# A change to a kernel

A Trainium2 kernel in raw Bass. Each change is traced through the code before it is run; then its result is given, and at the end why.

## The inputs

From the reference program:

~~~python
D_MODEL = 1024
BATCH = 1
SEQ = 512
DEPTH = 1
N_Q_HEADS = 16
N_KV_HEADS = 4
HEAD_DIM = 64
WINDOW = 128
ATTN_BLOCK = 128
ROPE_THETA = 500000.0
ROPE_DIM = HEAD_DIM // 4
HGRN_HEADS = 8
HGRN_DK = 128
HGRN_DV = 128
HGRN_CHUNK = 64
D_FF = 2816
ATTN_WIDTH = N_Q_HEADS * HEAD_DIM
KV_WIDTH = N_KV_HEADS * HEAD_DIM
HGRN_KWIDTH = HGRN_HEADS * HGRN_DK
HGRN_VWIDTH = HGRN_HEADS * HGRN_DV
IN_WIDTHS = (ATTN_WIDTH, KV_WIDTH, KV_WIDTH, HGRN_KWIDTH, HGRN_KWIDTH, HGRN_VWIDTH, HGRN_VWIDTH, D_MODEL, D_MODEL)
D_IN = sum(IN_WIDTHS)
DEEPNORM_ALPHA = (2 * DEPTH) ** 0.25
DEEPNORM_BETA = (8 * DEPTH) ** -0.25
LN_EPS = 1e-5
RMS_EPS = 1e-6
NEG_INF = -1e30
_first_inputs = first_inputs
_narrow_inputs = first_inputs
MIX_WIDTH = D_MODEL // 2
N_BRANCH = 4
EPS = 1e-6
RWKV_HEAD_DIM = 64
RWKV_HEADS = MIX_WIDTH // RWKV_HEAD_DIM
RWKV_DECAY_LORA = 64
RWKV_A_LORA = 64
RWKV_G_LORA = 128
RWKV_DECAY_SCALE = 0.6065306597
RWKV_GN_EPS = 64e-5
GLA_HEADS = 4
GLA_DV = MIX_WIDTH
def setup_inputs(seed=0):
    out = dict(first_inputs(seed))
    for name, value in second_inputs(seed + 1).items():
        if name != "x":
            out[name + "_2"] = value
    for name, value in third_inputs(seed + 2).items():
        if name != "x":
            out[name + "_3"] = value
    return out
def setup_inputs(seed=0):
    import zlib
    import numpy as np
    out = dict(_drawn_inputs(seed))
    spreads = {}
    factors = {'mlstm_i_bias_2': 200.0,
     'gm_ln_g_3': 25.336,
     'gm_ln_b_3': 27.659,
     'gm_b_s_3': 25.994,
     'fox_b_f_3': 46.544,
     'final_norm_g_3': 21.509,
     'ffn_norm_g_3': 3.215,
     'ffn_conv_b_3': 3.1,
     'fox_w_qkvf_3': 8.0,
     'fox_w_o_3': 8.0}
    for name, (base, spread) in spreads.items():
        noise = np.random.default_rng([zlib.crc32(name.encode()), seed]).standard_normal(out[name].shape)
        drawn = base * np.exp(spread * noise) if base else spread * noise
        out[name] = __import__('jax').numpy.asarray(drawn.astype(out[name].dtype))
    for name, factor in factors.items():
        out[name] = (out[name] * factor).astype(out[name].dtype)
    return out
~~~

## The kernel

This version passes the check below. Parts that the changes do not touch are left out, as marked.

~~~python
from contextlib import ExitStack
import numpy as np
import concourse.bass as bass
from concourse import mybir
F32 = mybir.dt.float32
F32R = mybir.dt.float32r
ACT = mybir.ActivationFunctionType
ALU = mybir.AluOpType
AX_X = mybir.AxisListType.X
P = 128
S = 512
TT = S // P
# ... lines 13 to 16 left out
CHUNK = 64
# ... lines 18 to 44 left out
        block = (s // (2 * half)) == (t // (2 * half))
# ... lines 46 to 90 left out
    def sb(self, name, shape, dtype=F32):
# ... lines 92 to 94 left out
    def sem(self, name):
        self.sems.append(self.stack.enter_context(self.nc.semaphore(f"{self.name}_{name}")))
        return self.sems[-1]
class InOrder:
    def __init__(self, eng, sem):
        self.eng, self.sem, self.base, self.n = eng, sem, 0, 0
# ... lines 101 to 107 left out
class Steps:
    def __init__(self, sem, names):
        self.sem, self.names = sem, names.split()
        assert len(set(self.names)) == len(self.names)
    def wait(self, eng, name, r=0):
        eng.wait_ge(self.sem, r * len(self.names) + self.names.index(name) + 1)
    def wait_round(self, eng, r):
        eng.wait_ge(self.sem, r * len(self.names))
    def done(self, ins, name):
        assert name in self.names
        ins.then_inc(self.sem, 1)
# ... lines 119 to 158 left out
    def __init__(self, make, name, shape, of=None):
        self.hi, self.lo = of or (make(f"{name}_hi", shape, F32R), make(f"{name}_lo", shape, F32R))
        self.value = self.hi.bitcast(F32) if hasattr(self.hi, "bitcast") else self.hi[:].bitcast(F32)
# ... lines 162 to 164 left out
    def comes(self, sem, base, step=1):
        self.ready = sem, base, step
    def wait(self, eng, k):
        if self.ready:
            sem, base, step = self.ready
            eng.wait_ge(sem, base + step * (k + 1))
class Feed:
    def __init__(self, st, cols, per, slots):
        self.per, self.slots = per, slots
        self.raw = st.sb("w_raw", [P, slots, cols])
        self.hi, self.lo = st.sb("w_hi", [P, slots, cols], F32R), st.sb("w_lo", [P, slots, cols], F32R)
        self.hi_value = self.hi[:, :, :].bitcast(F32)
        self.landed = [st.sem(f"w_landed{j}") for j in range(slots)]
        self.rounded, self.parted, self.used = st.sem("w_rounded"), st.sem("w_parted"), st.sem("w_used")
# ... lines 179 to 184 left out
        cols = source.shape[-1]
# ... lines 186 to 192 left out
    def rest(self, dve, r, m, cols):
        s, slot = self.at(r, m)
        dve.wait_ge(self.rounded, s + 1)
        dve.tensor_tensor(self.lo[:, slot, 0:cols], self.raw[:, slot, 0:cols], self.hi_value[:, slot, 0:cols],
                          ALU.subtract).then_inc(self.parted, 1)
# ... lines 198 to 241 left out
    def scalar(self, act, r, m):
        self.move(act, r, m)
        self.round_next(act, r, m)
# ... lines 245 to 261 left out
def attention(c, name, x, w_d, y, spans, group, qb=None, kb=None, vb=None, sinks=None, forget=None, rope=False):
# ... lines 263 to 266 left out
    with Stage(nc, name) as st:
# ... lines 268 to 278 left out
        vturned, zeroed, parted, outed, turned, q_ready, k_ready, v_ready = (
            st.sem(n) for n in ("vturned", "zeroed", "parted", "outed", "turned", "q_ready", "k_ready", "v_ready"))
        scored, maxed, exped, normed, transposed, copied, weighed, stored, chain, achain, rows_made, rows_here, picked = (
            st.sem(n) for n in ("scored", "maxed", "exped", "normed", "transposed", "copied", "weighed", "stored",
                                "chain", "achain", "rows_made", "rows_here", "picked"))
# ... lines 284 to 290 left out
        with nc.Block() as block:
            @block.sync
            def _(sp):
                rounds(sp, pairs, lambda r, first: ahead.sync(sp, r, first))
                ahead.sync_end(sp)
# ... lines 296 to 365 left out
            def _(act):
# ... lines 367 to 370 left out
                def body(p, first, last_round):
# ... lines 372 to 393 left out
                    def exps(u):
# ... lines 395 to 517 left out
def linear_recurrence(c, name, x, w_d, heads, y, kind, norm_g, qb=None, fb=None, vb=None, ogb=None, lb=None,
                      small=None, fup_d=None):
    nc = c.nc
    gla = kind == "gla"
    with Stage(nc, name) as st:
# ... lines 523 to 534 left out
        steps = Steps(st.sem("steps"),
                      "activated gated logged summed decays folded scored kcopied updated "
                      "states mixed squared meaned rooted stored")
# ... lines 538 to 545 left out
        with nc.Block() as block:
            @block.sync
            def _(sp):
                def body(h, first):
                    if gla:
                        if not first:
                            sp.wait_ge(fup_used, h)
                        sp.dma_start(fup[:, :], fup_d[h]).then_inc(fup_landed, 16)
                    ahead.sync(sp, h, first)
                rounds(sp, heads, body)
                ahead.sync_end(sp)
            @block.tensor
            def _(pe):
# ... lines 559 to 564 left out
                def body(h, first, last_round):
# ... lines 566 to 585 left out
                    for n in range(1, NC):
                        cols = slice(n * CHUNK, (n + 1) * CHUNK)
# ... lines 588 to 598 left out
            def _(act):
# ... lines 600 to 605 left out
                def body(h, first, last_round):
# ... lines 607 to 631 left out
                    for half in range(2):
                        rows = slice(64 * half, 64 * half + 64)
# ... lines 634 to 704 left out
                    steps.done(dve.tensor_tensor(y.lo[:, h, :], g[:, :], y.value[:, h, :], ALU.subtract), "stored")
# ... lines 706 to 708 left out
def causal_conv(dve, q, out, pad, taps, weight, bias, done=None):
    q(dve.tensor_scalar(out, pad[:, 0:S], weight(0), bias, ALU.mult, ALU.add))
    for i in range(1, taps):
        last = dve.scalar_tensor_tensor(out, pad[:, i:i + S], weight(i), out, ALU.mult, ALU.add)
# ... lines 713 to 720 left out
    def done(self, ins, name):
        ins.then_inc(self.sems[name], 1)
    def wait(self, eng, name, r, i=None):
        i = self.per[name] - 1 if i is None else i
        eng.wait_ge(self.sems[name], r * self.per[name] + i + 1)
def rwkv(c, name, x, w_d, up_d, y, lora, keep, kept):
    nc = c.nc
    with Stage(nc, name) as st:
# ... lines 729 to 740 left out
        steps = LEVELS - 1
# ... lines 742 to 755 left out
        with nc.Block() as block:
            @block.sync
            def _(sp):
                def body(p, first):
                    ahead.sync(sp, p, first)
                    if not first:
                        ev.wait(sp, "lora_up", p - 1)
                    sp.dma_start(up[:, :, :], up_d[p]).then_inc(landed, 16)
                rounds(sp, 4, body)
                sp.dma_start(kept, keep).then_inc(stowed, 16)
                ahead.sync_end(sp)
                sp.wait_ge(stowed, 16)
            @block.tensor
            def _(pe):
                ahead.tensor_start(pe)
                def body(p, first, last_round):
# ... lines 772 to 806 left out
                    for i in range(steps):
# ... lines 808 to 821 left out
                        if i in making and not last_round:
                            piece, half = making[i]
# ... lines 824 to 870 left out
                    for n in range(1, NC):
                        cols = slice(n * CHUNK, (n + 1) * CHUNK)
# ... lines 873 to 885 left out
            def _(act):
# ... lines 887 to 891 left out
                def body(p, first, last_round):
# ... lines 893 to 910 left out
                    for dst, n in ((bt, 1), (kt, 2)):
                        for half in range(2):
                            rows = heads[half]
# ... lines 914 to 1052 left out
                    ev.done(dve.tensor_tensor(y.lo[:, p, :], kn[:, :], y.value[:, p, :], ALU.subtract), "stored")
                rounds3(dve, 4, body, q)
class Flow:
    RAW, SLOTS, BANKS = 2, 3, 6
    def __init__(self, c, st):
        self.c, self.st = c, st
        self.raw = st.sb("w_raw", [P, self.RAW, D])
        self.hi, self.lo = st.sb("w_hi", [P, self.SLOTS, D], F32R), st.sb("w_lo", [P, self.SLOTS, D], F32R)
# ... lines 1061 to 1063 left out
        self.rounded, self.parted, self.used, self.done = (st.sem(n) for n in ("rounded", "parted", "used", "done"))
# ... lines 1065 to 1074 left out
    def round(self, act, s):
        if s >= len(self.sources):
            return
        cols = self.sources[s].shape[-1]
# ... lines 1079 to 1082 left out
    def rest(self, dve, s):
        if s >= len(self.sources):
            return
        cols = self.sources[s].shape[-1]
        dve.wait_ge(self.rounded, s + 1)
        dve.tensor_tensor(self.lo[:, s % self.SLOTS, 0:cols], self.raw[:, s % self.RAW, 0:cols],
                          self.hi_value[:, s % self.SLOTS, 0:cols], ALU.subtract).then_inc(self.parted, 1)
# ... lines 1090 to 1113 left out
class Linear:
# ... lines 1115 to 1118 left out
        self.pieces, self.banks, self.freed, self.ends = [], [], [], []
        for t, pieces in enumerate(tiles):
# ... lines 1121 to 1130 left out
    def sem(self, name):
        return self.flow.st.sem(f"{self.name}_{name}")
    def acc(self, t, bank=0):
        return self.flow.acc[:, self.banks[t][bank], :]
    def tensor(self, pe, after=None):
        seen = set()
        def piece(s, t, p, ks):
# ... lines 1138 to 1152 left out
    def scalar(self, act):
        for s, t, p in self.pieces:
            if s + 1 == self.ends[t]:
                self.act_epilogue(act, t)
            self.flow.round(act, s + self.flow.SLOTS)
# ... lines 1158 to 1191 left out
        self.padded, self.tapped, self.convolved, self.gated = (self.sem(n) for n in ("padded", "tapped", "convolved", "gated"))
# ... lines 1193 to 1202 left out
    def scalar(self, act):
        for s, t, p in self.pieces:
            gate = self.gate[:, self.parity(t), :]
            if p.bank == 0:
                self.tap(act, t, 0)
            else:
                act.wait_ge(self.convolved, t + 1)
                act.activation(gate, gate, ACT.Silu).then_inc(self.gated, 1)
                if len(self.taps) > 1:
                    self.tap(act, t, 1)
            self.flow.round(act, s + self.flow.SLOTS)
# ... lines 1214 to 1237 left out
class Merge(Linear):
# ... lines 1239 to 1246 left out
    def act_epilogue(self, act, t):
        self.wait_made(act, t)
        before = self.first + t - t % 2
# ... lines 1250 to 1274 left out
        self.squared, self.summed = self.sem("squared"), self.sem("summed")
# ... lines 1276 to 1291 left out
class LayerNorm:
    def __init__(self, flow, name, before, x, rs, small, g, b, pair=None, squares=None, sq=None):
        self.flow, self.name, self.before, self.x, self.pair, self.rs, self.small = flow, name, before, x, pair, rs, small
# ... lines 1295 to 1299 left out
        self.stated, self.msq, self.varied, self.rooted, self.centred, self.scaled, self.normed, self.hid, self.squared, self.summed = (
            flow.st.sem(f"{name}_{n}") for n in
            ("stated", "msq", "varied", "rooted", "centred", "scaled", "normed", "hid", "squared", "summed"))
# ... lines 1303 to 1346 left out
    def rest(self, dve, k):
        if self.pair is not None:
            dve.wait_ge(self.hid, k + 1)
            dve.tensor_tensor(self.pair.lo[:, k, :], self.x[:, k, :], self.pair.value[:, k, :],
                              ALU.subtract).then_inc(self.flow.done, 1)
        elif k:
            dve.wait_ge(self.squared, k + 1)
            if k >= 2:
                dve.wait_ge(self.summed, k - 1)
            dve.tensor_tensor(self.squares[:, :], self.squares[:, :], self.sq[:, k % 2, :], ALU.add).then_inc(self.summed, 1)
# ... lines 1357 to 1361 left out
        self.made, self.hid, self.squared, self.summed = (self.sem(n) for n in ("made", "hid", "squared", "summed"))
# ... lines 1363 to 1404 left out
    def __init__(self, flow, name, before, squares, rs, count, width=D):
        self.flow, self.before, self.squares, self.rs, self.count, self.width = flow, before, squares, rs, count, width
        self.stated, self.varied, self.rooted = (flow.st.sem(f"{name}_{n}") for n in ("stated", "varied", "rooted"))
# ... lines 1408 to 1411 left out
    def scalar(self, act, q):
        act.preload_act_table_set("natural_log_exp_and_others")
        act.wait_ge(self.varied, 1)
        q(act.activation(self.rs[:, :], self.rs[:, :], ACT.Ln))
        act.activation(self.rs[:, :], self.rs[:, :], ACT.Exp, scale=-0.5).then_inc(self.rooted, 1)
# ... lines 1417 to 1422 left out
        self.flow, self.before, self.r1, self.rs = flow, before, r1, rs
        self.stated, self.varied, self.rooted, self.ready = (
            flow.st.sem(f"{name}_{n}") for n in ("stated", "varied", "rooted", "ready"))
# ... lines 1426 to 1430 left out
    def scalar(self, act, q):
        act.preload_act_table_set("natural_log_exp_and_others")
        for n, out in enumerate((self.r1, self.rs)):
            act.wait_ge(self.varied, n + 1)
            q(act.activation(out[:, :], out[:, :], ACT.Ln))
            act.activation(out[:, :], out[:, :], ACT.Exp, scale=-0.5).then_inc(self.rooted, 1)
# ... lines 1437 to 1447 left out
class Normalise:
# ... lines 1449 to 1454 left out
    def scalar(self, act):
        for k in range(self.n):
            act.wait_ge(self.scaled, k + 1)
            act.activation(self.pair.hi[:, k, :], self.tmp[:, k % 2, :], ACT.Copy, scale=self.g(k)).then_inc(self.hid, 1)
    def rest(self, dve, k):
        dve.wait_ge(self.hid, k + 1)
        dve.scalar_tensor_tensor(self.pair.lo[:, k, :], self.tmp[:, k % 2, :], self.g(k), self.pair.value[:, k, :], ALU.mult,
                                 ALU.subtract).then_inc(self.flow.done, 1)
# ... lines 1463 to 1490 left out
        self.hid, self.parted = flow.st.sem(f"{name}_hid"), flow.st.sem(f"{name}_parted")
        pair.comes(self.parted, 0)
    def scalar(self, act, k):
        act.wait_ge(self.landed[k // 2], 16)
        act.activation(self.pair.hi[:, k, :], self.x[:, k, :], ACT.Copy).then_inc(self.hid, 1)
# ... lines 1496 to 1501 left out
        self.flow, self.x, self.rs, self.column, self.v, self.rows = flow, x, rs, column, v, rows
# ... lines 1503 to 1527 left out
    def tensor(self, pe, after=None):
# ... lines 1529 to 1570 left out
class Gate:
    GROUPS, PER = 8, 2
    def __init__(self, flow, name, v, rows, u, ws, bs, wsum, shift, mean, rstd, mixed, pair):
        self.flow, self.v, self.rows, self.u, self.ws, self.bs = flow, v, rows, u, ws, bs
        self.wsum, self.shift, self.mean, self.rstd, self.mixed, self.pair = wsum, shift, mean, rstd, mixed, pair
# ... lines 1576 to 1586 left out
        self.landed, self.varied, self.rooted, self.ready, self.masked, self.summed, self.made, self.gated, self.hid = (
            st.sem(f"{name}_{n}") for n in
            ("landed", "varied", "rooted", "ready", "masked", "summed", "made", "gated", "hid"))
# ... lines 1590 to 1621 left out
    def scalar(self, act, q):
        act.preload_act_table_set("natural_log_exp_and_others")
        act.wait_ge(self.varied, 1)
        q(act.activation(self.rstd[:, :, :], self.rstd[:, :, :], ACT.Ln))
        act.activation(self.rstd[:, :, :], self.rstd[:, :, :], ACT.Exp, scale=-0.5).then_inc(self.rooted, 1)
        for m in range(self.n):
            act.wait_ge(self.gated, m + 1)
            act.activation(self.pair.hi[:, m, :], self.mixed[:, m % 2, :], ACT.Copy).then_inc(self.hid, 1)
    def rest(self, dve, m):
        dve.wait_ge(self.hid, m + 1)
        dve.tensor_tensor(self.pair.lo[:, m, :], self.mixed[:, m % 2, :], self.pair.value[:, m, :],
                          ALU.subtract).then_inc(self.flow.done, 1)
    def vector(self, dve, q):
# ... lines 1635 to 1645 left out
        for m in range(self.n):
# ... lines 1647 to 1651 left out
            mixed = self.mixed[:, m % 2, :]
# ... lines 1653 to 1659 left out
class Squares:
    def __init__(self, flow, name, x, n, squares, sq):
        self.x, self.n, self.squares, self.sq = x, n, squares, sq
        self.squared, self.summed = flow.st.sem(f"{name}_squared"), flow.st.sem(f"{name}_summed")
    def scalar(self, act):
        for k in range(self.n):
            if k >= 3:
                act.wait_ge(self.summed, k - 2)
            act.activation(self.sq[:, k % 2, :] if k else self.squares[:, :], self.x[:, k, :], ACT.Square).then_inc(self.squared, 1)
    def vector(self, dve):
        for k in range(1, self.n):
            dve.wait_ge(self.squared, k + 1)
# ... lines 1672 to 1702 left out
class Side:
    RAW, SLOTS = 2, 4
    def __init__(self, c, st, banks, more):
        self.c, self.st, self.banks, self.more = c, st, banks, more
        self.landed = [st.sem(f"landed{j}") for j in range(self.RAW)]
        self.rounded, self.parted, self.used, self.moved, self.gathered = (
            st.sem(n) for n in ("rounded", "parted", "used", "moved", "gathered"))
        self.pieces, self.free, self.n_moved, self.n_gathered, self.gates = [], [], 0, 0, []
# ... lines 1711 to 1713 left out
        self.raw = st.sb("w_raw", [P, self.RAW, D])
        slots = lambda t: [t[:, n, :] for n in range(2)]
        self.hi = slots(st.sb("w_hi", [P, 2, D], F32R)) + slots(self.more[0])
        self.lo = slots(st.sb("w_lo", [P, 2, D], F32R)) + slots(self.more[1])
# ... lines 1718 to 1736 left out
    def sync(self, sp):
        for s, (_, _, source, _, _, _) in enumerate(self.pieces):
            if s >= self.RAW:
                sp.wait_ge(self.parted, s - self.RAW + 1)
            sp.dma_start(self.raw[:, s % self.RAW, 0:source.shape[-1]], source).then_inc(self.landed[s % self.RAW], 16)
    def tensor(self, pe, steps):
        for _ in range(steps):
# ... lines 1744 to 1748 left out
            if k == 0:
                pe.wait_ge(self.parted, s + 1)
# ... lines 1751 to 1753 left out
            for n, (w, v) in enumerate(((self.hi, x.hi), (self.hi, x.lo), (self.lo, x.hi))):
# ... lines 1755 to 1759 left out
    def round(self, act, s):
        if s < len(self.pieces):
            cols = self.pieces[s][2].shape[-1]
            act.wait_ge(self.landed[s % self.RAW], 16 * (s // self.RAW + 1))
# ... lines 1764 to 1781 stand in the diff
            bank = self.banks[s % 2]
            if kind != "sum":
# ... lines 1784 to 1792 left out
            self.round(act, s + self.SLOTS)
        self.at_act = min(self.at_act + n, len(self.pieces))
    def vector(self, dve, q, n):
        for s in range(self.at_dve, min(self.at_dve + n, len(self.pieces))):
            kind, _, _, _, out, _ = self.pieces[s]
            if kind == "sum":
                gate, gate_here, t, to, so_far = out
                dve.wait_ge(self.used, s + 1)
                dve.wait_ge(self.moved, gate_here)
                if so_far is None:
                    dve.tensor_tensor(to[:, t, :], gate, self.banks[s % 2], ALU.mult).then_inc(self.gathered, 1)
# ... lines 1804 to 1810 stand in the diff
def evenly(n, shares, i):
    return n * (i + 1) // shares - n * i // shares
class Branch:
    HEADS = 4
    def __init__(self, side, name, low, y):
        self.side, self.c, self.name, self.low, self.y = side, side.c, name, low, y
        self.inputs, self.beside = [], []
    def sem(self, name):
        return self.side.st.sem(f"{self.name}_{name}")
    def ask(self, x, w_d, outs):
        self.inputs.append([self.side.input(x, w_d[:, m, :], out) for m, out in enumerate(outs)])
    def steps_beside(self, h):
        first, last = self.beside[h]
        return sum(kt for _, _, _, kt, _, _ in self.side.pieces[first:last])
class Lanes:
# ... lines 1826 to 1849 left out
    def scalar(self, act, q, b):
        c, pre, u = self.c, self.pre, self.u
        act.activation(pre[:, 0, :], self.low[:, 0, :], ACT.Identity, bias=c.col("lane_b", 0)).then_inc(self.biased, 1)
        act.activation(pre[:, 2, :], self.low[:, 0, :], ACT.Identity, bias=c.col("lane_b", 2)).then_inc(self.biased, 1)
        act.wait_ge(self.moved, 1)
        act.activation(pre[:, 1, :], b[0][:, :], ACT.Identity, bias=c.col("lane_b", 1)).then_inc(self.biased, 1)
        act.wait_ge(self.biased, 3)
        act.preload_act_table_set("natural_log_exp_and_others")
        q(act.activation(u[:, :, :], pre[:, 1:3, :], ACT.Abs))
        q(act.activation(u[:, :, :], u[:, :, :], ACT.Exp, scale=-1.0))
        act.activation(u[:, :, :], u[:, :, :], ACT.Ln, bias=1.0).then_inc(self.soft, 1)
        act.activation(self.rate[:, :], c.col("lane_b", 3), ACT.Exp).then_inc(self.rated, 1)
    def vector(self, dve, q):
# ... lines 1863 to 1874 left out
        dve.tensor_tensor(pre[:, 0, :], pre[:, 0, :], u[:, 0, :], ALU.subtract).then_inc(self.laned, 1)
# ... lines 1876 to 1897 left out
class Gla(Branch):
    def __init__(self, side, name, low, y, sb, inbox):
# ... lines 1900 to 1907 left out
        self.steps = Steps(self.sem("steps"), "activated gated logged summed decays folded scored kcopied updated "
                                              "states mixed squared meaned rooted stored")
        y.comes(self.steps.sem, 0, len(self.steps.names))
    def sync(self, sp, fup_d):
        sp.dma_start(self.fup[:, :, :], fup_d.rearrange("h p f -> p h f")).then_inc(self.fup_landed, 16)
    def tensor(self, pe, b):
        c, side, steps = self.c, self.side, self.steps
        box, qd, kinv, kend, kt, v, a, state = self.box, self.qd, self.kinv, self.kend, self.kt, self.v, self.a, self.state
        pe.wait_ge(self.fup_landed, 16)
        for h in range(self.HEADS):
# ... lines 1918 to 1941 left out
            for m in range(1, NC):
                cols = slice(m * CHUNK, (m + 1) * CHUNK)
# ... lines 1944 to 1946 left out
            steps.wait(pe, "squared", h)
            steps.done(pe.matmul(b[3][:, :], c.tab("ones"), self.u[:, :], start=True, stop=True), "meaned")
            side.tensor(pe, n - 42)
    def scalar(self, act, q, b):
        c, side, steps = self.c, self.side, self.steps
# ... lines 1952 to 1954 left out
        for h in range(self.HEADS):
# ... lines 1956 to 1958 left out
            if h:
                steps.wait(act, "stored", h - 1)
# ... lines 1961 to 1971 left out
            steps.wait(act, "scored", h)
            q(act.activation(v[:, :, :], b[5][:, :].rearrange(by_tile, t=TT), ACT.Copy))
            for half in range(2):
                rows = slice(64 * half, 64 * half + 64)
# ... lines 1976 to 1980 left out
            steps.wait(act, "mixed", h)
            steps.done(act.activation(u[:, :], b[2][:, :], ACT.Square), "squared")
            share(2)
            steps.wait(act, "meaned", h)
# ... lines 1985 to 1990 left out
    def vector(self, dve, q, b, then):
        c, side, steps, y = self.c, self.side, self.steps, self.y
# ... lines 1993 to 1995 left out
        for h in range(self.HEADS):
            first, last_ = self.beside[h]
            share = lambda i: side.vector(dve, q, (2, 2, 0, 4)[i])
            steps.wait(dve, "activated", h)
# ... lines 2000 to 2014 left out
            steps.wait(dve, "scored", h)
# ... lines 2016 to 2027 left out
            if h == self.HEADS - 1:
                then.start(dve, q)
            steps.wait(dve, "rooted", h)
            q(dve.scalar_tensor_tensor(g[:, :], g[:, :], c.col("gla_ng"), og[:, :], ALU.mult, ALU.mult))
            q(dve.tensor_tensor(g[:, :], g[:, :], b[2][:, :], ALU.mult))
            q(dve.tensor_copy(y.hi[:, h, :], g[:, :]))
            steps.done(dve.tensor_tensor(y.lo[:, h, :], g[:, :], y.value[:, h, :], ALU.subtract), "stored")
            share(3)
class Mlstm(Branch):
    def __init__(self, side, lanes, name, low, y, sb, pad, inbox):
        super().__init__(side, name, low, y)
        self.lanes, self.pad, self.box = lanes, pad, inbox
# ... lines 2040 to 2049 stand in the diff
            n = self.steps_beside(h)
            beside = lambda some: side.tensor(pe, some)
            pe.wait_ge(self.picked, h + 1)
            if h:
# ... lines 2054 to 2060 stand in the diff
            for j in range(TT):
                last = pe.matmul(b[j][:, 0:S - j * P], qk[:, 1, tile_cols(j)], qk[:, 0, j * P:S], start=True, stop=True)
            steps.done(last, "scored")
            for t in range(TT):
                last = pe.transpose(b[4][:, tile_cols(t)], self.box[0][:, tile_cols(t)], c.tab("ident"))
            last.then_inc(self.vturned, 1)
            beside(8)
            pe.wait_ge(self.v_ready, h + 1)
            for j in range(TT):
                pe.wait_ge(self.weighted, TT * h + j + 1)
# ... lines 2071 to 2073 left out
            steps.done(last, "mixed")
            beside(12)
            steps.wait(pe, "squared", h)
            steps.done(pe.matmul(b[0][:, :], c.tab("ones"), self.u[:, :], start=True, stop=True), "meaned")
            beside(n - 24)
# ... lines 2079 to 2085 stand in the diff
            if h == 0:
# ... lines 2087 to 2096 stand in the diff
                last = act.activation(e[:, j, 0:P], top[:, tile_cols(j)], ACT.Exp, bias=lanes.a_col[:, j, h:h + 1])
                if j < TT - 1:
# ... lines 2099 to 2101 left out
            steps.done(last, "exps")
            act.wait_ge(self.vturned, h + 1)
            act.activation(v[:, :, :], b[4][:, :].rearrange("p (t f) -> p t f", t=TT), ACT.Copy).then_inc(self.v_ready, 1)
            side.scalar(act, 1)
            steps.wait(act, "mixed", h)
            steps.done(act.activation(u[:, :], b[5][:, :], ACT.Abs), "absden")
            side.scalar(act, 1)
            steps.wait(act, "divided", h)
            steps.done(act.activation(u[:, :], hh[:, :], ACT.Square), "squared")
            steps.wait(act, "meaned", h)
# ... lines 2112 to 2115 left out
            if h < self.HEADS - 1:
                self.activate(act, h + 1)
            side.scalar(act, 4)
    def convolve(self, dve, q, h, n):
        self.side.here(dve, self.inputs[h][n])
        causal_conv(dve, q, self.qk[:, n, :], self.pad[:, n, :], 4, lambda i: self.c.col("ml_cw", h * 8 + n * 4 + i),
                    self.c.col("ml_cb", h * 2 + n), self.convolved if n else None)
    def start(self, dve, q):
        pick_row(dve, self.c, self.pick[:, :], 0).then_inc(self.picked, 1)
        for n in range(2):
            self.convolve(dve, q, 0, n)
    def vector(self, dve, q, b, then):
        c, side, steps, y = self.c, self.side, self.steps, self.y
        u, top, em, hh, e = self.u, self.top, self.em, self.hh, self.e
# ... lines 2130 to 2136 stand in the diff
                pick_row(dve, c, self.pick[:, :], h + 1).then_inc(self.picked, 1)
            steps.wait(dve, "scored", h)
            for j in range(TT):
                ej = e[:, j, 0:S - j * P]
                dve.scalar_tensor_tensor(ej, b[j][:, 0:S - j * P], 0.125, ej, ALU.mult, ALU.mult).then_inc(self.weighted, 1)
            side.vector(dve, q, 1)
            if h < self.HEADS - 1:
                self.convolve(dve, q, h + 1, 0)
            steps.wait(dve, "absden", h)
            q(dve.tensor_tensor(hh[:, :], u[:, :], em[:, :], ALU.max))
            q(dve.reciprocal(hh[:, :], hh[:, :]))
            steps.done(dve.tensor_tensor(hh[:, :], hh[:, :], b[4][:, :], ALU.mult), "divided")
            side.vector(dve, q, 1)
            if h < self.HEADS - 1:
                self.convolve(dve, q, h + 1, 1)
            steps.wait(dve, "rooted", h)
# ... lines 2153 to 2159 stand in the diff
class Ssd(Branch):
    def __init__(self, side, lanes, name, low, y, sb, pad, box):
# ... lines 2162 to 2165 left out
        self.picked, self.convolved, self.activated, self.masked, self.expd, self.weighted = (
            self.sem(n) for n in ("picked", "convolved", "activated", "masked", "expd", "weighted"))
        self.steps = Steps(self.sem("steps"), "rows turned mixed stored")
# ... lines 2169 to 2173 left out
    def tensor(self, pe, b):
        c, side, steps, conv, e, xz, lanes = self.c, self.side, self.steps, self.conv, self.e, self.xz, self.lanes
        for i in range(self.HEADS):
            n = self.steps_beside(i)
            x_at, b_at, c_at = self.place(i)
            pe.wait_ge(self.picked, 2 * (i + 1))
            if i:
                steps.wait(pe, "stored", i - 1)
# ... lines 2182 to 2184 left out
            pe.wait_ge(self.activated, i + 1)
# ... lines 2186 to 2192 left out
            for h in range(2):
                for j in range(TT):
                    pe.wait_ge(self.weighted, 8 * i + 4 * h + j + 1)
                    last = pe.matmul(b[5][:, j * P:S], xz[:, h, j, :], e[j][:, h, :],
                                     start=h == 0 and j == 0, stop=h == 1 and j == TT - 1)
            steps.done(last, "mixed")
            side.tensor(pe, n - n * 60 // 100)
    def activate(self, act, q, i):
        self.side.here(act, self.inputs[i][1])
        q.free(act.activation(self.z[:, i % 2, :], self.box, ACT.Silu))
# ... lines 2203 to 2213 stand in the diff
            for h in range(2):
                head = 2 * i + h
# ... lines 2216 to 2222 left out
            if i < self.HEADS - 1:
# ... lines 2224 to 2237 left out
    def picks(self, dve, i):
        for h in range(2):
            pick_row(dve, self.c, self.pick[:, h, :], 2 * i + 8 + h).then_inc(self.picked, 1)
# ... lines 2241 to 2244 left out
    def vector(self, dve, q, b):
        c, side, steps, conv, cs, e, xz, lanes = self.c, self.side, self.steps, self.conv, self.cs, self.e, self.xz, self.lanes
        tiles = "p (t f) -> p t f"
        mask = c.tab("mask_after")[:, 0:P].rearrange("p (o t) -> p o t", o=1).broadcast_to([P, TT, P])
        for i in range(self.HEADS):
            first, end = self.beside[i]
            steps.wait(dve, "rows", i)
# ... lines 2252 to 2257 left out
            for h in range(2):
                for j in range(TT):
                    dve.wait_ge(self.expd, 8 * i + 4 * h + j + 1)
                    q(dve.tensor_tensor(e[j][:, h, :], e[j][:, h, :], self.scores(b, j), ALU.mult))
                    dve.tensor_scalar(xz[:, h, j, 64 * h:64 * h + 64], b[0][:, j * P + 64 * h:j * P + 64 * h + 64],
                                      lanes.dt_col[:, j, 2 * i + h:2 * i + h + 1], None, ALU.mult).then_inc(self.weighted, 1)
# ... lines 2264 to 2267 left out
            steps.wait(dve, "mixed", i)
            x = conv[:, self.place(i)[0], :]
            q(dve.scalar_tensor_tensor(x, x, c.col("sd_d", i), b[5][:, :], ALU.mult, ALU.add))
            steps.done(dve.tensor_tensor(self.y[:, i, :], x, self.z[:, i % 2, :], ALU.mult), "stored")
# ... lines 2272 to 2275 left out
        self.gates, self.so_far, self.pair, self.last = gates, so_far, pair, last
# ... lines 2277 to 2288 left out
def branches(nc, c, a, xn, y_0, y_1, y_2, y_s, part, low, gates, inbox_a, inbox_b, more):
    with Stage(nc, "br") as st:
# ... lines 2291 to 2302 left out
        gla = place("gla", lambda sb: Gla(side, "gla", low[:, 0, :], y_1, sb, box))
        ml = place("ml", lambda sb: Mlstm(side, lanes, "ml", low[:, 0, :], y_2, sb, pad_m, box_m))
        sd = place("sd", lambda sb: Ssd(side, lanes, "sd", low[:, 0, :], y_s, sb, pad_s, box_s))
# ... lines 2306 to 2312 left out
        first = len(side.pieces)
        given = {(sd, 0): [0], (sd, 1): [1], (sd, 2): [2], (sd, 3): [3, 4, 5]}
        for n, (branch, h) in enumerate(order):
            at = len(side.pieces)
            nth, y = {gla: (0, y_0), ml: (1, y_1), sd: (2, y_2)}[branch]
# ... lines 2318 to 2321 left out
            for t in given.get((branch, h), []):
                side.sigmoid(xn, a["mg2_w"][t, 3, :, 0:D], gates[t])
            side.gated(xn, y, 4, [(t, a["mg2_w"][t, nth]) for t in (2 * h, 2 * h + 1)], part, part if nth else None)
            branch.beside.append((at, len(side.pieces)))
        with nc.Block() as block:
            @block.sync
# ... lines 2328 to 2333 stand in the diff
                side.tensor(pe, first * DT)
                lanes.tensor_turn(pe, b)
                lanes.tensor_ends(pe, b)
                gla.tensor(pe, b)
                ml.tensor(pe, b)
                sd.tensor(pe, b)
            @block.scalar
            def _(act):
                q = InOrder(act, achain)
                side.scalar_first(act)
                side.scalar(act, 1)
# ... lines 2345 to 2356 stand in the diff
                side.vector(dve, q, first - 1)
                lanes.vector_columns(dve, q, b)
                lanes.vector_decays(dve, q, b)
                q(dve.memset(pad_m[:, :, 0:3], 0.0))
                gla.vector(dve, q, b, ml)
                q(dve.memset(pad_s[:, :, 0:3], 0.0))
                ml.vector(dve, q, b, sd)
                sd.vector(dve, q, b)
def first_ffn(c, a, x, xn, hidden, gate, sums):
    nc = c.nc
    with Stage(nc, "s1") as st:
        f = Flow(c, st)
        x_landed, landed = [st.sem(f"x_landed{n}") for n in range(4)], st.sem("landed")
        given, normed = xn.view(), xn.view()
        split = Split(f, "sx", x, x_landed, given)
# ... lines 2372 to 2376 left out
            def _(sp):
                f.load(sp, 0)
                f.load(sp, 1)
                for n in range(4):
                    sp.dma_start(x[:, 2 * n:2 * n + 2, :], a["x"][:, 2 * n:2 * n + 2, :]).then_inc(x_landed[n], 16)
                for s in (2, 3):
                    f.load(sp, s)
                sp.dma_start(c.table[:, :], a["table"]).then_inc(landed, 16)
                sp.dma_start(c.column[:, :], a["column"]).then_inc(landed, 16)
                f.load_from(sp, 4)
            @block.tensor
            def _(pe):
                up.tensor(pe)
                down.tensor(pe)
                pe.wait_ge(landed, 32)
                ln.tensor(pe)
            @block.scalar
            def _(act):
                q = InOrder(act, f.achain)
                f.round(act, 0)
                split.scalar(act, 0)
                f.round(act, 1)
                for k in range(1, DT):
                    split.scalar(act, k)
                f.round(act, 2)
                up.scalar(act)
                down.scalar(act)
                act.wait_ge(landed, 32)
                ln.scalar(act, q)
            @block.vector
            def _(dve):
                q = InOrder(dve, f.dchain)
                f.rest(dve, 0)
                split.vector(dve, 0)
                f.rest(dve, 1)
                for k in range(1, DT):
                    split.vector(dve, k)
                f.rest(dve, 2)
                up.vector(dve, q)
                down.vector(dve, q)
                ln.vector(dve, q)
# ... lines 2418 to 2435 left out
            def _(sp):
                f.load_from(sp, 0)
            @block.tensor
            def _(pe):
                mg.tensor(pe)
                wo.tensor(pe)
                ln2.tensor(pe)
                up.tensor(pe)
                down.tensor(pe)
                ln3.tensor(pe)
                root.tensor(pe)
                narrow.tensor(pe)
            @block.scalar
            def _(act):
                q = InOrder(act, f.achain)
                f.round_first(act)
                mg.scalar(act)
                wo.scalar(act)
                ln2.scalar(act, q)
                up.scalar(act)
                down.scalar(act)
                ln3.scalar(act, q)
                root.scalar(act, q)
                norm.scalar(act)
                narrow.scalar(act)
            @block.vector
            def _(dve):
                q = InOrder(dve, f.dchain)
                f.rest_first(dve)
                mg.vector(dve, q)
                wo.vector(dve, q)
                ln2.vector(dve, q)
                up.vector(dve, q)
                down.vector(dve, q)
                ln3.vector(dve, q)
                root.vector(dve)
                norm.vector(dve)
                narrow.vector(dve, q)
# ... lines 2474 to 2518 left out
            def _(sp):
                for s in range(gmv.s0):
                    f.load(sp, s)
                    if 2 <= s < 2 + DT:
                        sp.dma_start(x[:, s - 2, :], kept[:, s - 2, :]).then_inc(x_back[s - 2], 16)
                gms.load(sp, a["gm_bs"], a["gm_ws"], down.first)
                f.load_from(sp, gmv.s0)
# ... lines 2526 to 2594 left out
def last_ffn(c, a, x, xn, y, hidden, w, rs, out_d):
    nc = c.nc
    with Stage(nc, "s4") as st:
        f = Flow(c, st)
        finished, stored = st.sem("finished"), st.sem("stored")
        raw = xn.view()
# ... lines 2601 to 2608 left out
            def _(sp):
                f.load_from(sp, 0)
                for k in range(DT):
                    sp.wait_ge(finished, k + 1)
                    sp.dma_start(out_d[:, k, :], x[:, k, :]).then_inc(stored, 16)
                sp.wait_ge(stored, 16 * DT)
            @block.tensor
            def _(pe):
                wo.tensor(pe)
                up.tensor(pe, {0: root.tensor})
                down.tensor(pe)
                root_f.tensor(pe)
            @block.scalar
            def _(act):
                q = InOrder(act, f.achain)
                f.round_first(act)
                wo.scalar(act)
                root.scalar(act, q)
                up.scalar(act)
                down.scalar(act)
                root_f.scalar(act, q)
# ... lines 2630 to 2642 left out
def build(nc, a, out_d):
    with ExitStack() as keep:
# ... lines 2645 to 2653 left out
        with ExitStack() as blocks:
# ... lines 2655 to 2669 left out
            with ExitStack() as s:
                half = lambda n: s.enter_context(nc.sbuf_tensor(n, [P, FT, S], F32R))
# ... lines 2672 to 2674 left out
            with ExitStack() as s:
# ... lines 2676 to 2684 left out
                with ExitStack() as s2:
                    inboxes = [sb(f"inbox_{n}", [P, 2064], s2) for n in "ab"]
                    gates = [low, late]
# ... lines 2688 to 2695 left out
            with ExitStack() as s:
                mixed = pair("mixed", 2 * DT, s)
# ... lines 2698 to 2710 left out
def lay_out(i):
# ... lines 2712 to 2749 left out
    gates = [tiles(ga), tiles(gh)]
# ... lines 2751 to 2845 left out
~~~

## The check

Each version is built for the chip and then run in the instruction-level simulator with its race detector on. The run must end, and the outputs must be finite and agree with the reference within bounds. A version can fail by a data race, a semaphore race, a deadlock, NaN or inf, wrong values, a read of memory that it has not written, or a refusal by the build. The simulator fills memory that was never written with NaN and refuses most reads of bytes that still belong to an earlier tile.

## Change 1, to the kernel above

~~~diff
--- before.py
+++ after.py
@@ -1764,18 +1764,15 @@
             if s >= self.SLOTS:
                 act.wait_ge(self.used, s - self.SLOTS + 1)
             act.activation(self.hi[s % self.SLOTS][:, 0:cols], self.raw[:, s % self.RAW, 0:cols], ACT.Copy).then_inc(self.rounded, 1)
-    def rest(self, dve, s):
-        if s < len(self.pieces):
-            cols = self.pieces[s][2].shape[-1]
-            dve.wait_ge(self.rounded, s + 1)
-            dve.tensor_tensor(self.lo[s % self.SLOTS][:, 0:cols], self.raw[:, s % self.RAW, 0:cols],
-                              self.hi[s % self.SLOTS][:, 0:cols].bitcast(F32), ALU.subtract).then_inc(self.parted, 1)
+    def rests(self, pool):
+        for s, piece in enumerate(self.pieces):
+            cols = piece[2].shape[-1]
+            pool.wait_ge(self.rounded, s + 1)
+            pool.tensor_tensor(self.lo[s % self.SLOTS][:, 0:cols], self.raw[:, s % self.RAW, 0:cols],
+                               self.hi[s % self.SLOTS][:, 0:cols].bitcast(F32), ALU.subtract).then_inc(self.parted, 1)
     def scalar_first(self, act):
         for s in range(self.SLOTS):
             self.round(act, s)
-    def vector_first(self, dve):
-        for s in range(self.SLOTS):
-            self.rest(dve, s)
     def scalar(self, act, n):
         for s in range(self.at_act, min(self.at_act + n, len(self.pieces))):
             kind, _, _, _, out, bias = self.pieces[s]
@@ -1804,7 +1801,6 @@
                 else:
                     q(dve.tensor_tensor(gate, gate, self.banks[s % 2], ALU.mult))
                     dve.tensor_tensor(to[:, t, :], so_far[:, t, :], gate, ALU.add).then_inc(self.gathered, 1)
-            self.rest(dve, s + self.SLOTS)
         self.at_dve = min(self.at_dve + n, len(self.pieces))
     def here(self, eng, count):
         eng.wait_ge(self.moved, count)
@@ -2040,10 +2036,10 @@
         self.pick, self.qk, self.v, self.og = sb("pick", [P, P]), sb("qk", [P, 2, S]), sb("v", [P, TT, P]), sb("og", [P, S])
         self.u, self.em, self.hh, self.top = (sb(n, [P, S]) for n in ("u", "em", "hh", "top"))
         self.e = sb("e", [P, TT, S])
-        self.picked, self.convolved, self.gates, self.activated, self.vturned, self.v_ready, self.weighted = (
-            self.sem(n) for n in ("picked", "convolved", "gates", "activated", "vturned", "v_ready", "weighted"))
-        self.steps = Steps(self.sem("steps"), "rows topped exps scored mixed absden divided squared meaned rooted stored")
-        y.comes(self.steps.sem, 0, len(self.steps.names))
+        self.picked, self.convolved, self.activated, self.vturned, self.v_ready, self.weighted, self.rowed, self.given = (
+            self.sem(n) for n in ("picked", "convolved", "activated", "vturned", "v_ready", "weighted", "rowed", "given"))
+        self.steps = Steps(self.sem("steps"), "topped exps scored mixed absden divided squared meaned rooted")
+        y.comes(self.given, 0)
     def tensor(self, pe, b):
         c, side, steps, qk, v, e, lanes = self.c, self.side, self.steps, self.qk, self.v, self.e, self.lanes
         for h in range(self.HEADS):
@@ -2054,7 +2050,7 @@
                 steps.wait(pe, "divided", h - 1)
             for m, row in enumerate((lanes.top, lanes.floor)):
                 last = pe.matmul(b[4 + m][:, :], self.pick[:, :], row, start=True, stop=True)
-            steps.done(last, "rows")
+            last.then_inc(self.rowed, 1)
             beside(4)
             pe.wait_ge(self.activated, h + 1)
             steps.wait(pe, "exps", h)
@@ -2079,7 +2075,7 @@
     def activate(self, act, h):
         act.wait_ge(self.convolved, h + 1)
         act.activation(self.qk[:, :, :], self.qk[:, :, :], ACT.Silu).then_inc(self.activated, 1)
-    def scalar(self, act, q, b):
+    def scalar(self, act, q, b, before):
         c, side, steps, lanes = self.c, self.side, self.steps, self.lanes
         box, og, u, top, em, e, v, hh = self.box, self.og, self.u, self.top, self.em, self.e, self.v, self.hh
         for h in range(self.HEADS):
@@ -2087,10 +2083,12 @@
                 self.activate(act, h)
             side.here(act, self.inputs[h][-1])
             if h:
-                steps.wait(act, "stored", h - 1)
+                act.wait_ge(self.given, h)
+            else:
+                before.steps.wait(act, "stored", before.HEADS - 1)
             q.free(act.activation(og[:, :], box[1], ACT.Sigmoid))
             act.preload_act_table_set("natural_log_exp_and_others")
-            steps.wait(act, "rows", h)
+            act.wait_ge(self.rowed, h + 1)
             q.free(act.activation(em[:, :], b[5][:, :], ACT.Exp, scale=-1.0))
             steps.wait(act, "topped", h)
             for j in range(TT):
@@ -2130,7 +2128,7 @@
         tiles = "p (t f) -> p t f"
         mask = c.tab("mask_after")[:, 0:P].rearrange("p (o t) -> p o t", o=1).broadcast_to([P, TT, P])
         for h in range(self.HEADS):
-            steps.wait(dve, "rows", h)
+            dve.wait_ge(self.rowed, h + 1)
             steps.done(dve.tensor_tensor(top[:, :].rearrange(tiles, t=TT), mask, b[4][:, :].rearrange(tiles, t=TT), ALU.subtract),
                        "topped")
             if h < self.HEADS - 1:
@@ -2153,7 +2151,7 @@
             q(dve.scalar_tensor_tensor(u[:, :], u[:, :], c.col("ml_ng", h), self.og[:, :], ALU.mult, ALU.mult))
             q(dve.tensor_tensor(u[:, :], u[:, :], hh[:, :], ALU.mult))
             q(dve.tensor_copy(y.hi[:, h, :], u[:, :]))
-            steps.done(dve.tensor_tensor(y.lo[:, h, :], u[:, :], y.value[:, h, :], ALU.subtract), "stored")
+            dve.tensor_tensor(y.lo[:, h, :], u[:, :], y.value[:, h, :], ALU.subtract).then_inc(self.given, 1)
             if h == self.HEADS - 1:
                 then.start(dve, q)
             side.vector(dve, q, 6)
@@ -2203,11 +2201,12 @@
         act.wait_ge(self.convolved, i + 1)
         tiles = self.conv[:, i % 2:i % 2 + 3, :]
         act.activation(tiles, tiles, ACT.Silu).then_inc(self.activated, 1)
-    def scalar(self, act, q, b):
+    def scalar(self, act, q, b, before):
         side, steps, cs, e, lanes = self.side, self.steps, self.cs, self.e, self.lanes
         for i in range(self.HEADS):
             first, end = self.beside[i]
             if i == 0:
+                act.wait_ge(before.given, before.HEADS)
                 self.activate(act, q, i)
             act.preload_act_table_set("natural_log_exp_and_others")
             steps.wait(act, "rows", i)
@@ -2328,6 +2327,9 @@
             def _(sp):
                 gla.sync(sp, a["gla_fup"])
                 side.sync(sp)
+            @block.gpsimd
+            def _(pool):
+                side.rests(pool)
             @block.tensor
             def _(pe):
                 lanes.tensor_move(pe, b)
@@ -2345,12 +2347,11 @@
                 lanes.scalar(act, q, b)
                 side.scalar(act, first - 1)
                 gla.scalar(act, q, b)
-                ml.scalar(act, q, b)
-                sd.scalar(act, q, b)
+                ml.scalar(act, q, b, gla)
+                sd.scalar(act, q, b, ml)
             @block.vector
             def _(dve):
                 q = InOrder(dve, dchain)
-                side.vector_first(dve)
                 gla.zero(dve)
                 side.vector(dve, q, 1)
                 lanes.vector(dve, q)
~~~

### Trace

1. Hunks in order.
   - `Side.rest` and `vector_first` go. `rests(pool)` does every `lo = raw - hi` on GpSimd, waiting on `rounded` and incrementing `parted`. It touches `raw`, `hi`, `lo`.
   - `Side.vector` loses `self.rest(dve, s + self.SLOTS)`.
   - `Mlstm.__init__` drops `gates`, adds `rowed` and `given`, cuts `steps` to nine names and calls `y.comes(self.given, 0)`.
   - PE "rows" becomes `rowed`. ACT waits on `given`, or on gla's "stored" for h=0, then on `rowed`. DVE waits on `rowed` and increments `given`.
   - `Ssd.scalar` waits on `before.given` before its first `activate`.
   - `branches` adds a gpsimd stream, passes `gla` and `ml` as `before`, and drops `vector_first`.

2. Is the new operation legal on GpSimd? `self.raw`, `self.hi` and `self.lo` come from `st.sb`, so those are SBUF. Slots 2 and 3 come from `self.more`, which ACT and DVE already used as weight slots and PE reads as matmul operands; PE reads only SBUF. The Trainium skill bars GpSimd from PSUM, and no PSUM operand appears. It also gives elementwise `tensor_tensor` as a GpSimd operation. The F32R output and bitcast input are those the DVE instruction had. Partition k goes to the same core for every operand, and no pool instruction reads what another pool instruction wrote, so the warning about consecutive Pool instructions has nothing to bite on.

3. Is the ring raw/hi/lo still ordered?
   - s=0: `sp` loads `raw[0]`, ACT rounds into `hi[0]`, `rounded`=1; pool waits for 1, writes `lo[0]`, `parted`=1; PE waits `parted` >= 1.
   - s=2: `sp` waits `parted` >= 1 before refilling `raw[0]`. By then pool has read it, and ACT's read preceded `rounded`=1.
   - s=4: ACT waits `used` >= 1 before overwriting `hi[0]`. PE's use followed `parted` >= 1, so pool's read of `hi[0]` is over. Pool waits `rounded` >= 5, which lies behind `used` >= 1, so PE has finished `lo[0]`.
   - Last piece: `rests` covers every s once. `self.pieces` is filled before `nc.Block()`.

   Each of these hazards has its own wait. Pool is the only visible incrementer of `parted`, so no count can be met by another engine's increment.

4. Can the streams lock up? Pool waits only on `rounded`. ACT's `round` waits on `landed` and `used`, and neither depends on DVE through `rest` any more. A dependence has been taken out of the cycle.

5. What did the old placement supply for nothing? `parted` carried DVE progress to PE and, through `used`, to ACT; `rounded` carried ACT progress to DVE. Every hand-over has to be re-checked without those paths.

6. Nine-name `steps`: can an increment come out of order?
   - Round 0 runs topped=1 (DVE), exps=2 (ACT after topped), scored=3 (PE after exps), mixed=4, absden=5 (ACT after mixed), divided=6, squared=7, meaned=8, rooted=9. Each waits for the one before; mixed follows scored on PE.
   - Round 1 topped=10: DVE waited "rooted" of round 0, which is 9, earlier in its stream.
   - Round 3 ends at 36.

   PE's rows for h+1 wait only "divided" of h, so they may precede the end of round h. They now count in `rowed`, and the storing counts in `given`, each with one engine incrementing. That early increment would have upset the eleven-name chain; it cannot upset this one.

7. PSUM around ml rows. For h=1 PE writes `b[4]` and `b[5]` after "divided" of 0. DVE's last read of `b[4]` is that very instruction, and ACT's Abs of `b[5]` preceded it. At h=0 PE waits `picked` >= 1, made in gla h=3; after that the visible gla reader on DVE uses `b[2]`. Writing `b[0]` to `b[3]` waits for "exps", and ACT got there after gla "stored" of round 3 (value 60). So the `b[2]` read is finished.

8. ml buffers from head to head.
   - `og`, `em`, `u`: ACT rewrites them after `given` >= h, and DVE's last reads precede that increment.
   - `e`: PE's reads precede "mixed", then "rooted", then `given`.
   - `pick`: DVE rewrites after `rowed` >= h+1.
   - `qk`: rewritten after "scored" of h.
   - `box[0]`: refilled after `vturned`, if the input order is as the reads suggest.

9. `pad`: ACT's moves used to be held back by DVE through `parted`. In head h, ACT's `side.scalar` calls move the next inputs. ACT has already passed `activate(h)`, which waits `convolved` >= h+1, incremented with the second convolution of head h. Both reads of the pad are over. The same holds in sd through `convolved` >= i+1.

10. Shared space between branches, if `place` overlays them. Entering ml, ACT's first new output `og` follows `before.steps.wait(act, "stored", before.HEADS - 1)`. `activate(0)` comes earlier but touches only `qk`, which DVE wrote in `start` and signalled. DVE reaches "stored" after "rooted", which ACT has already issued in gla, so the wait cannot hang. Entering sd, `act.wait_ge(before.given, before.HEADS)` needs 4, reached before `then.start`; ACT has issued everything DVE needs for that. sd `z[i % 2]` is reused two heads later; ACT's wait on "rows" of i follows PE's wait for "stored" of i-1.

11. Does PE read `y_2` correctly? `wait` asks `given` >= k+1. DVE increments `given` with the `lo` write of tile k, after the chained `hi` copy, so both halves are there. The later sums in sd use that pair.

12. Do the side "sum" pieces need `rest`? DVE still waits `used` and `moved` itself. Reuse of the gate buffers and banks sits in omitted lines (1744 to 1753, 1784 to 1792) and cannot be closed here; `gathered` exists for it. Gla's PE lines 1918 to 1941 are also omitted. Its ACT side still waits "stored" of h-1 and PE follows the `steps` chain. Lanes publish through `laned`, `soft` and `moved`.

13. Weighing. No visible access is left unordered, no count is wrong and no wait is circular. The riskiest new access is ACT's first write of `og` over space gla may still hold, closed by `before.steps.wait(act, "stored", before.HEADS - 1)`. What remains is a race hidden in gla's, lanes' or the gate ring's omitted lines, had they leaned on the old `parted` path. The forecast is a pass.

Verdict before the run: it passes the check (chance of passing: 75 in 100).

### Result

The version passed the check.

## Why change 1 passed

A near version failed with a semaphore race:

~~~text
SemaphoreRace: Activation (I-16709) waits for semaphore $138 br_ml_steps >= 11, which can be met by DVE (I-17455) (incremented it to 11) and also by DVE (I-17455) (incremented it to 11), PE (I-14720) (incremented it to 12), DVE (I-17467) (incremented it to 13): on hardware the wait may pass after either.
~~~

From that version to this one (the hunks that bear on the fault; 2 others are left out):

~~~diff
--- before.py
+++ after.py
@@ -2037,8 +2037,8 @@
         self.u, self.em, self.hh, self.top = (sb(n, [P, S]) for n in ("u", "em", "hh", "top"))
         self.e = sb("e", [P, TT, S])
-        self.picked, self.convolved, self.gates, self.activated, self.vturned, self.v_ready, self.weighted = (
-            self.sem(n) for n in ("picked", "convolved", "gates", "activated", "vturned", "v_ready", "weighted"))
-        self.steps = Steps(self.sem("steps"), "rows topped exps scored mixed absden divided squared meaned rooted stored")
-        y.comes(self.steps.sem, 0, len(self.steps.names))
+        self.picked, self.convolved, self.activated, self.vturned, self.v_ready, self.weighted, self.rowed, self.given = (
+            self.sem(n) for n in ("picked", "convolved", "activated", "vturned", "v_ready", "weighted", "rowed", "given"))
+        self.steps = Steps(self.sem("steps"), "topped exps scored mixed absden divided squared meaned rooted")
+        y.comes(self.given, 0)
     def tensor(self, pe, b):
         c, side, steps, qk, v, e, lanes = self.c, self.side, self.steps, self.qk, self.v, self.e, self.lanes
@@ -2051,5 +2051,5 @@
             for m, row in enumerate((lanes.top, lanes.floor)):
                 last = pe.matmul(b[4 + m][:, :], self.pick[:, :], row, start=True, stop=True)
-            steps.done(last, "rows")
+            last.then_inc(self.rowed, 1)
             beside(4)
             pe.wait_ge(self.activated, h + 1)
@@ -2084,10 +2084,10 @@
             side.here(act, self.inputs[h][-1])
             if h:
-                steps.wait(act, "stored", h - 1)
+                act.wait_ge(self.given, h)
             else:
                 before.steps.wait(act, "stored", before.HEADS - 1)
             q.free(act.activation(og[:, :], box[1], ACT.Sigmoid))
             act.preload_act_table_set("natural_log_exp_and_others")
-            steps.wait(act, "rows", h)
+            act.wait_ge(self.rowed, h + 1)
             q.free(act.activation(em[:, :], b[5][:, :], ACT.Exp, scale=-1.0))
             steps.wait(act, "topped", h)
@@ -2129,5 +2129,5 @@
         mask = c.tab("mask_after")[:, 0:P].rearrange("p (o t) -> p o t", o=1).broadcast_to([P, TT, P])
         for h in range(self.HEADS):
-            steps.wait(dve, "rows", h)
+            dve.wait_ge(self.rowed, h + 1)
             steps.done(dve.tensor_tensor(top[:, :].rearrange(tiles, t=TT), mask, b[4][:, :].rearrange(tiles, t=TT), ALU.subtract),
                        "topped")
@@ -2152,5 +2152,5 @@
             q(dve.tensor_tensor(u[:, :], u[:, :], hh[:, :], ALU.mult))
             q(dve.tensor_copy(y.hi[:, h, :], u[:, :]))
-            steps.done(dve.tensor_tensor(y.lo[:, h, :], u[:, :], y.value[:, h, :], ALU.subtract), "stored")
+            dve.tensor_tensor(y.lo[:, h, :], u[:, :], y.value[:, h, :], ALU.subtract).then_inc(self.given, 1)
             if h == self.HEADS - 1:
                 then.start(dve, q)
~~~

The easiest place to break is Mlstm's step count between heads, once DVE no longer increments `parted`. PE issues head h+1's "rows" matmuls after `picked`, "divided" of head h and its own "meaned" of head h, with no printed wait on DVE's "stored" of head h, so they can finish before it.

The near version kept "rows" and "stored" in one eleven-name semaphore. There `steps.wait(act, "stored", h - 1)` at h=1 means `br_ml_steps >= 11`. The message lists DVE's increment to 11, PE's to 12 and DVE's to 13 with nothing ordering PE's after the wait or after DVE's to 11; they are likely "stored", the next "rows" and the next "topped". If PE's early "rows" supplies a count, ACT may run the `og` Sigmoid while DVE still reads `self.og` (not run).

Here `last.then_inc(self.rowed, 1)` takes PE's early increment out, and `given` counts only DVE's stores, awaited by `act.wait_ge(self.given, h)`. The nine names left form a strict chain.

In the kernel before the change PE's `beside(n - 24)` likely waited for `parted` counts that DVE made in `side.vector(dve, q, 6)`, after "stored"; the piece counts are not printed.

The rule is that an increment a wait did not count, if it could stand in for one that it did count, must be ordered after the wait or after the increments it counted; the message reports a breach of it.

On a chip. No chip run of this version is shown, and a pass in the simulator leaves that open.

The trace in hindsight. The forecast was right. Step 6 decided it: rows of h+1 "may precede the end of round h", and the early increment "would have upset the eleven-name chain". Its values recount: topped of round 1 is 10, round 3 ends at 36; gla's 15 names give 60 in step 7. Step 6's "wait only" is too narrow: PE also waits `picked`, and its wait for "squared" of h stands earlier in its stream. Step 13, though, ranks the `og` write over gla's space as riskiest; that gla wait already stood in the near version, and the failure shown lay in the ml step count. Step 10 rests on the unseen body of `place`, step 12 on omitted gate-ring, gla and lanes lines, step 8's `box[0]` on the unseen input order. The pass settles those doubts for the simulator's run only.

To carry over. When work moves to another engine and its semaphore stops carrying the old engine's progress, recheck each shared step counter: an increment that can now come before both a wait and an earlier-named increment which that wait counts needs its own semaphore, or a wait that orders it.
